# A change to a kernel

A Trainium2 kernel in Tile. Each change is traced through the code before it is run; then its result is given, and at the end why.

## The inputs

From the reference program:

~~~python
D_MODEL = 1024
BATCH = 1
SEQ = 256
DEPTH = 2
MEM_TOKENS = 256
N_BRANCH = 4
BRANCH_DIM = 512
CONV_DIM = 512
CONV_WIDTH = 3
DSA_HEADS = 8
DSA_HEAD_DIM = 64
IDX_HEADS = 8
IDX_DIM = 64
TOPK_MAX = 256
Q_BLOCK = 128
HG_HEADS = 4
HG_DK = 128
HG_DV = 128
HG_CHUNK = 64
MEM_HEADS = 4
MEM_HEAD_DIM = 128
ROPE_THETA = 500000.0
ROT_DIM = DSA_HEAD_DIM // 4
FFN_DIM = ((8 * D_MODEL // 3 + 255) // 256) * 256
EPS = 1e-6
SPLIT_SIZES = (CONV_DIM, CONV_DIM, CONV_DIM,
               DSA_HEADS * DSA_HEAD_DIM, DSA_HEAD_DIM, DSA_HEAD_DIM,
               IDX_HEADS * IDX_DIM, IDX_DIM, IDX_HEADS,
               HG_HEADS * HG_DK, HG_HEADS * HG_DK, HG_HEADS * HG_DV, HG_HEADS * HG_DV,
               MEM_HEADS * MEM_HEAD_DIM,
               N_BRANCH * D_MODEL)
IN_COLS = sum(SPLIT_SIZES)
GRID_W = 64
CTX_LEN = 256
CHUNK = GRID_W
N_EVEN = (DEPTH + 1) // 2
N_ODD = DEPTH // 2
GDN_HEADS = 4
GDN_DK = 128
GDN_DV = 128
GDN_QK = GDN_HEADS * GDN_DK
SHORT_CONV = 3
def setup_inputs(seed=0):
    out = dict(first_inputs(seed))
    for name, value in second_inputs(seed + 1).items():
        if name != "x":
            out[name + "_2"] = value
    return out
def setup_inputs(seed=0):
    import zlib
    import numpy as np
    out = dict(_drawn_inputs(seed))
    spreads = {}
    factors = {'dsa_q_norm': 8.0,
     'dsa_k_norm': 8.0,
     'hgrn_lower_bounds': 4.127,
     'hgrn_out_norm': 5.352,
     'mem_norm': 8.0,
     'mem_q_norm': 8.0,
     'mem_k_norm': 8.0,
     'ctx_2': 3.241,
     'c_ctx_2': 5.3,
     'mod_b_2': 3.051,
     'norm1_w_2': 8.0,
     'norm2_w_2': 8.0,
     'gdn_a_log_2': 3.087,
     'gdn_norm_w_2': 8.0,
     'gla_gate_w_2': 3.795,
     'gla_gate_b_2': 8.0,
     'gla_norm_w_2': 8.0,
     'hy_pos_w1_2': 4.086,
     'hy_pos_b1_2': 8.0,
     'hy_pos_w2_2': 3.466,
     'hy_pos_b2_2': 8.0,
     'hy_pos_w3_2': 3.66,
     'hy_pos_b3_2': 8.0,
     'hy_freq_2': 8.0,
     'hy_filt_out_2': 3.42,
     'final_norm_w_2': 2.803}
    for name, (base, spread) in spreads.items():
        noise = np.random.default_rng([zlib.crc32(name.encode()), seed]).standard_normal(out[name].shape)
        drawn = base * np.exp(spread * noise) if base else spread * noise
        out[name] = jnp.asarray(drawn.astype(out[name].dtype))
    for name, factor in factors.items():
        out[name] = (out[name] * factor).astype(out[name].dtype)
    return out
~~~

## The kernel

This version passes the check below. Parts that the changes do not touch are left out, as marked.

~~~python
import math
from contextlib import ExitStack, contextmanager
from itertools import chain
import numpy as np
import concourse.bass as bass
import concourse.tile as tile
from concourse import mybir
F32 = mybir.dt.float32
F32R = mybir.dt.float32r
I32 = mybir.dt.int32
U32 = mybir.dt.uint32
AF = mybir.ActivationFunctionType
OP = mybir.AluOpType
AX = mybir.AxisListType
D = 1024
S = 256
# ... lines 17 to 36 left out
def _constants():
# ... lines 38 to 40 left out
    lo = i % 64
    same = ch[:, None] == ch[None, :]
    parts = []
    def add(name, a):
        a = np.asarray(a, f).reshape(128, -1)
        o = sum(p.shape[1] for p in parts)
        CST_COLS[name] = (o, a.shape[1])
        parts.append(a)
    add("ident", np.eye(128))
    add("ones", np.ones((128, 128)))
    add("tri0", same & (i[:, None] <= i[None, :]))
# ... lines 52 to 57 stand in the diff
    neg = np.zeros((128, 256), f)
    neg[:, 128:] = np.where(i[None, :] <= i[:, None], 0.0, NEG)
    add("causal", neg)
    rot = np.zeros((128, 128), f)
    for r in range(2):
        for a in range(8):
            rot[64 * r + 8 + a, 64 * r + a] = -1.0
            rot[64 * r + a, 64 * r + 8 + a] = 1.0
    add("rot", rot)
    add("ind64", np.stack([ch == 0, ch == 1], 1))
    inv = (f(1.0) / (f(500000.0) ** (np.arange(0, 16, 2, dtype=f) / f(16)))).astype(f)
# ... lines 69 to 77 left out
def _constants2():
# ... lines 79 to 83 left out
    def add(name, a):
        a = np.asarray(a, f).reshape(128, -1)
        o = sum(p.shape[1] for p in parts)
        CST2_COLS[name] = (o, a.shape[1])
        parts.append(a)
# ... lines 89 to 94 left out
    for b in (16, 32):
        for d in range(2):
            half = (j // b) % 2
            cols = j[half == d]
            add(f"lm{b}_{d}", (cols[None, :] // (2 * b) == lo[:, None] // (2 * b)) & ((lo[:, None] // b) % 2 != d))
# ... lines 100 to 136 left out
for _name, _n in PARAMS:
    P_COLS[_name] = sum(max(abs(m), 1) for _, m in PARAMS[:len(P_COLS)])
NP = sum(max(abs(m), 1) for _, m in PARAMS)
# ... lines 140 to 152 left out
TILE_AT = {}
for _name, _tiles in TILES.items():
    _o = 0
    for _key, _pieces in _tiles:
        _n = sum(w for _, w in _pieces)
        TILE_AT[_name, _key] = (_o, _n)
        _o += ROWS.get(_name, D) * _n
def _unit(cols):
    return (KU, 256) if cols > 128 else (2 * KU, 128)
def layout(inputs):
    out = {}
    cols = []
    for name, n in PARAMS:
        v = inputs[name].reshape(-1)
        if n > 0:
            cols.append(v.reshape(n, 128))
        elif n < 0:
            cols.append(np.tile(v.reshape(-n, 64), (1, 2)))
        else:
            cols.append(np.concatenate([v, np.zeros(64, v.dtype)])[None])
    out["params"] = np.ascontiguousarray(np.concatenate(cols, 0).T)
    for name in ("x", "mem", "ctx_2"):
        out[name + "_T"] = np.ascontiguousarray(inputs[name][0].reshape(S, KT, 128).transpose(2, 1, 0)).reshape(128, KT * S)
    for name, tiles in TILES.items():
        w = inputs[name]
        w = w.reshape((-1,) + w.shape[-2:])
        parts = []
        for _, pieces in tiles:
            cut = [w[:, :, c:c + n] if c is not None else np.zeros(w.shape[:2] + (n,), w.dtype) for c, n in pieces]
            t = cut[0] if len(cut) == 1 else np.concatenate(cut, 2)
            step = 256 if name == "mod_w_2" else _unit(t.shape[2])[0] * 128
            for r in range(0, t.shape[1], step):
                u = t[:, r:r + step]
                u = u.reshape(u.shape[0], -1, 128, u.shape[2]).transpose(0, 2, 1, 3)
                parts.append(u.reshape(u.shape[0], -1))
# ... lines 188 to 191 left out
        self.tiles = tiles
# ... lines 193 to 196 left out
        self.h, self.l, self.n, self.pb, self.lp = h, l, n, pb, lp
class K:
# ... lines 199 to 201 left out
        self.bank, self.mmbank = "aux", "mm"
# ... lines 203 to 209 left out
        self.ps = es.enter_context(tc.tile_pool(name="ps", bufs=4, space=bass.MemoryType.PSUM))
# ... lines 211 to 225 left out
    def finish(self):
        for _ in self.bg or ():
# ... lines 228 to 233 left out
        return self.ps.tile([128, 512], F32, tag="mm", bufs=MMB, name="mm")
    def aux(self):
        return self.ps.tile([128, 512], F32, tag=self.bank, bufs=AXB[self.bank], name="aux")
    @contextmanager
    def banks(self, tag):
        was, self.bank = self.bank, tag
        yield
        self.bank = was
# ... lines 242 to 244 left out
        self.wpool, self.wb, self.mmbank, self.bank = lp, wb, bank, bank
        yield
        self.wpool, self.wb, self.mmbank, self.bank = was
    def c(self, name):
        o, n = CST_COLS[name]
        return self.cst[:, o:o + n]
    def setup(self):
        nc, A = self.nc, self.A
        self.cst = self.const.tile([128, CST.shape[1]], F32, name="cst")
        self.ident = self.c("ident")
        self.ones = self.c("ones")
# ... lines 256 to 264 left out
    def later(self, *dst):
        for t in dst:
# ... lines 267 to 279 left out
    def rstd(self, src, pt):
        nc = self.nc
        acc = None
        for k in range(KT):
# ... lines 284 to 289 left out
            if k >= NSQ - 1:
                for tb in range(2):
                    nc.tensor.matmul(pt[:, tb:tb + 1], sq[:, tb * 128:(tb + 1) * 128], self.ones[:, :1],
# ... lines 293 to 296 left out
    def rstd_bcast(self, src, r=None, bank="aux2"):
# ... lines 298 to 301 left out
        for tb in range(2):
            self.nc.tensor.matmul(pb[:, tb * 128:(tb + 1) * 128], r[:, tb:tb + 1].to_broadcast([128, 128]), self.ident,
                                  start=True, stop=True)
        return pb[:, :S]
    def ahead(self, src, g, lp, shift=None, parts=None):
# ... lines 307 to 309 left out
        if shift is not None:
            two = shift[:, :, None].to_broadcast([128, KT, 2])
            nc.vector.tensor_copy(uh[:, :, S:], two)
            nc.vector.tensor_tensor(ul[:, :, S:], two, uh[:, :, S:], OP.subtract)
# ... lines 314 to 317 left out
        return Ahead(uh, ul, n, lp.tile([128, S], F32, name="upb"), lp)
    def s_ahead(self, u, at, bank="mm", mws=((0, 128), (128, 128)), t=None):
# ... lines 320 to 336 left out
        for i, (p, (_, mw)) in enumerate(zip(ps, mws)):
# ... lines 338 to 341 left out
    def norm_ahead(self, u, src, bank="aux2"):
# ... lines 343 to 346 left out
    def norm_split(self, src, g, hh, hl, shift=None, r=None, bank="aux2", u=None):
# ... lines 348 to 360 left out
        self.nc.scalar.activation(hi, src, AF.Copy, scale=g)
        self.nc.vector.scalar_tensor_tensor(lo, src, g, hi, op0=OP.mult, op1=OP.subtract)
# ... lines 363 to 365 left out
    def weights(self, name, i, key, kt=KT):
        nc = self.nc
        units = {}
        o, cols = TILE_AT[name, key]
        src = self.A["t_" + name][i]
# ... lines 371 to 388 left out
        nc.tensor.matmul(ps, wh, xh, start=start, stop=False)
        nc.tensor.matmul(ps, wh, xl, start=False, stop=False)
        nc.tensor.matmul(ps, wl, xh, start=False, stop=stop)
    def s_tiles(self, ps, at, xh, xl, kt=KT, first=True, last=True, x0=0, mws=((0, 128), (128, 128)), k0=0):
# ... lines 393 to 462 left out
    def residual(self, k, ps, gcol=None):
# ... lines 464 to 469 left out
    def b1_setup(self):
# ... lines 471 to 496 left out
        for l in range(2):
            kv = self.b1_mem_kv(l, st, st, memh, meml, rm, None if l else ats)
# ... lines 499 to 540 left out
        for src, dst in ((lbv, lnlb), (oml, lnoml)):
# ... lines 542 to 565 left out
    def b1_mem_kv(self, l, lp, st, memh, meml, rm, at):
# ... lines 567 to 569 left out
        for i, ps in self.t_form("mem_w_kv", l, 0, 1024, memh, meml, at):
            dst = mk if i < 2 else mv
            for b in range(2):
                nc.scalar.activation(dst[:, b, (i % 2) * 256:(i % 2) * 256 + 256], ps[:, b * 256:(b + 1) * 256], AF.Copy,
                                     scale=rm[:, b:b + 1])
# ... lines 575 to 634 left out
    def br_b(self, l, hh, hl, lp, op):
# ... lines 636 to 640 left out
        for i, ps in self.s_form("w_in", l, O_DQ, 512, hh, hl):
# ... lines 642 to 648 left out
                    nc.tensor.matmul(pss[:, o:o + 2], sq[:, m, tb * 128:(tb + 1) * 128], self.c("ind64"), start=True,
                                     stop=True)
        at = self.weights("w_in", l, "k")
        ps = self.mm()
# ... lines 653 to 658 left out
            nc.tensor.matmul(pss[:, 16 + tb:17 + tb], sqk[:, tb * 128:(tb + 1) * 128], self.c("ind64")[:, 0:1],
                             start=True, stop=True)
# ... lines 661 to 671 left out
        at = self.weights("w_in", l, "v")
        ps = self.mm()
        self.s_tiles(ps, at, hh, hl, mws=((0, 72),))
# ... lines 675 to 684 left out
        for i, ps in self.s_form("w_in", l, O_IQ, 512, hh, hl):
# ... lines 686 to 691 left out
        for tb in range(2):
# ... lines 693 to 696 left out
            for jp in range(2):
                for u in range(2):
# ... lines 699 to 705 left out
                    nc.scalar.activation(rl[:, :, :ns], ps.rearrange("p (j s) -> p j s", j=2)[:, :, :ns], AF.Relu,
                                         scale=0.125)
# ... lines 708 to 723 left out
        for jp in range(2):
            py = self.aux()
            for u in range(2):
                r = slice(64 * u, 64 * u + 64)
                pT = lp.tile([128, 2, 2, S], F32, tag="bpT", bufs=2, name="bpT")
                for tb in range(2):
# ... lines 730 to 732 left out
                    pair = slice(hd[0], hd[1] + 1, 2)
# ... lines 734 to 739 left out
                    nc.vector.tensor_tensor(lv, ps.rearrange("p (j s) -> p j s", j=2)[:, :, :ns],
                                            bias[:, tb, None, :ns].to_broadcast(sh), OP.add)
# ... lines 742 to 744 left out
                    for jj, o in enumerate(hd):
                        nc.scalar.activation(lg[:, jj, :ns], lg[:, jj, :ns], AF.Exp, bias=nb[:, o:o + 1],
                                             scale=qs[:, o:o + 1], accum_out=sm[:, o:o + 1])
                    nc.vector.reciprocal(sm[:, pair], sm[:, pair])
                    nc.vector.tensor_tensor(lv, lv, sm[:, pair, None].to_broadcast(sh), OP.mult)
# ... lines 750 to 754 left out
                    nc.scalar.copy(pT[:, :, :tb + 1, tb * 128:(tb + 1) * 128],
# ... lines 756 to 762 left out
    def br_c(self, l, hh, hl, lp, op, first=None):
# ... lines 764 to 767 left out
    def br_c_pair(self, l, p, hh, hl, lp, bh, bl, first):
# ... lines 769 to 773 left out
        def silu2(dst, v):
            sg = lp.tile([128, 2, S], F32, tag="sg2", bufs=1, name="sg2")
            nc.scalar.activation(sg, v, AF.Tanh, scale=0.5)
            nc.vector.scalar_tensor_tensor(dst, sg, 1.0, v, op0=OP.add, op1=OP.mult)
        if first:
            z, hv = first
        else:
            z = lp.tile([128, 2, 256], F32, tag="cz", name="cz")
            hv = lp.tile([128, 2, 256], F32, name="chv")
            nc.scalar.copy(z, one(self.t_form("w_in", l, O_GF + c0, 256, hh, hl)))
            nc.scalar.copy(hv, one(self.t_form("w_in", l, O_GI + c0, 256, hh, hl)))
        hk = lp.tile([128, 2, 256], F32, name="chk")
        nc.scalar.activation(hk, z, AF.Sigmoid, scale=-1.0)
        lf = lp.tile([128, 2, 256], F32, name="clf")
        e = lp.tile([128, 2, 256], F32, name="ce")
        nc.vector.scalar_tensor_tensor(e, z, -1.0, z, op0=OP.mult, op1=OP.min)
        nc.scalar.activation(e, e, AF.Exp)
        nc.scalar.activation(e, e, AF.Ln, bias=1.0)
        nc.vector.scalar_tensor_tensor(lf, z, 0.0, e, op0=OP.min, op1=OP.subtract)
        if l == 1:
            lb = lp.tile([128, 3, 256], F32, name="clb")
            for i in range(3):
                nc.sync.dma_start(lb[:, i, :], self.lbd[i:i + 1, c0:c0 + 256].to_broadcast([128, 256]))
            def rows(i):
                return lb[:, None, i, :].to_broadcast([128, 2, 256])
            nc.vector.tensor_tensor(hk, hk, rows(0), OP.mult)
            nc.vector.tensor_tensor(lf, lf, rows(2), OP.add)
            nc.vector.tensor_tensor(z, lf, rows(1), OP.subtract)
            nc.vector.scalar_tensor_tensor(z, z, -1.0, z, op0=OP.mult, op1=OP.min)
            nc.scalar.activation(z, z, AF.Exp)
            nc.scalar.activation(z, z, AF.Ln, bias=1.0)
            nc.vector.tensor_tensor(lf, lf, rows(1), OP.max)
            nc.vector.tensor_tensor(lf, lf, z, OP.add)
# ... lines 807 to 810 left out
        e1 = lp.tile([128, 2, S], F32, name="ce1")
        e2 = lp.tile([128, 2, S], F32, name="ce2")
        e3 = lp.tile([128, 2, S], F32, name="ce3")
        ps = self.aux()
        for h in range(2):
            for tb in range(2):
                nc.tensor.matmul(ps[:, h * S + tb * 128:h * S + (tb + 1) * 128], lf[:, tb, h * 128:(h + 1) * 128],
# ... lines 818 to 821 left out
        nc.vector.tensor_tensor(e1.rearrange("p h (c t) -> p (h c) t", t=64), v, ref.to_broadcast([128, 8, 64]),
                                OP.subtract)
        nc.scalar.activation(e3, ps.rearrange(M2, m=2), AF.Exp)
        nc.scalar.activation(e2, e1, AF.Exp, scale=-1.0)
        nc.scalar.activation(e1, e1, AF.Exp)
        nc.vector.scalar_tensor_tensor(e1, e1, 0.5, hq, op0=OP.mult, op1=OP.mult)
        dl = lp.tile([128, 2, 4], F32, name="cdl")
        nc.vector.tensor_copy(dl, e3.rearrange("p h (c t) -> p h c t", t=64)[:, :, :, 63])
        nc.vector.scalar_tensor_tensor(e3, e3, 0.5, hq, op0=OP.mult, op1=OP.mult)
        ps = self.aux()
# ... lines 832 to 835 left out
        nc.vector.tensor_tensor(e2, e2, ps.rearrange(M2, m=2), OP.mult)
        ps = self.aux()
        for tb in range(2):
            nc.tensor.matmul(ps[:, tb * 256:(tb + 1) * 256], self.c("rev0"), lf[:, tb, :], start=True, stop=True)
        nc.scalar.activation(e, ps.rearrange(M2, m=2), AF.Exp)
        nc.vector.tensor_tensor(hk, hk, e, OP.mult)
        AT = lp.tile([128, 4, 64], F32, name="cAT")
        nc.vector.memset(AT, 0.0)
        ps = self.aux()
        for h in range(2):
            for c in range(4):
                u, tb = c % 2, c // 2
                o = (tb * 2 + h) * 64
                self.chunk_scores(ps, o, u, e2[:, h, c * 64:(c + 1) * 64], e1[:, h, c * 64:(c + 1) * 64], 0)
        self.masked(AT, ps[:, :256].rearrange("p (n t) -> p n t", t=64), 0)
        ST = lp.tile([128, 3, 2, 128], F32, name="cST")
        for c in range(3):
# ... lines 853 to 859 left out
            else:
                for h in range(2):
                    nc.vector.scalar_tensor_tensor(ST[:, c, h, :], ST[:, c - 1, h, :], dl[:, h, c:c + 1],
                                                   ps[:, h * 128:(h + 1) * 128], op0=OP.mult, op1=OP.add)
        on = lp.tile([128, 2, 256], F32, tag="cz", name="con")
        ss = lp.tile([128, 4], F32, name="css")
        for tb in range(2):
            po = self.aux()
            for h in range(2):
                for u in range(2):
                    c = 2 * tb + u
                    o = po[64 * u:64 * u + 64, h * 128:(h + 1) * 128]
                    nc.tensor.matmul(o, AT[64 * u:64 * u + 64, tb * 2 + h, :],
                                     hv[64 * u:64 * u + 64, tb, h * 128:(h + 1) * 128], start=True, stop=(c == 0))
                    if c:
                        nc.tensor.matmul(o, e3[:, h, c * 64:(c + 1) * 64], ST[:, c - 1, h, :], start=False, stop=True)
            nc.vector.tensor_copy(on[:, tb, :], po[:, :256])
# ... lines 877 to 882 left out
        ps = self.aux()
# ... lines 884 to 888 left out
        nc.vector.scalar_tensor_tensor(gg, ps.rearrange(M2, m=2), self.col("hgrn_out_norm", l), gg, op0=OP.mult,
                                       op1=OP.mult)
        self.tap(f"y_c{l}{p}", gg)
        self.split_scaled(gg, 0.5, bh[:, 2 * p:2 * p + 2, :], bl[:, 2 * p:2 * p + 2, :])
    def br_m(self, l, hh, hl, mkT, mv, lp, op):
# ... lines 894 to 896 left out
        for i, ps in self.s_form("w_in", l, O_MQ, 512, hh, hl):
# ... lines 898 to 900 left out
            nc.scalar.activation(q[:, 2 * i:2 * i + 2, :], v, AF.Copy, scale=self.col("mem_q_norm", l))
            for m in range(2):
                for tb in range(2):
                    o = tb * 4 + 2 * i + m
                    nc.tensor.matmul(pss[:, o:o + 1], sq[:, m, tb * 128:(tb + 1) * 128], self.ones[:, :1], start=True,
# ... lines 906 to 915 left out
        for h in range(4):
# ... lines 917 to 919 left out
            pair = slice(h, h + 5, 4)
# ... lines 921 to 928 left out
            for tb in range(2):
                o = tb * 4 + h
                nc.scalar.activation(p[:, tb, :], pv[:, tb, :], AF.Exp, bias=nb[:, o:o + 1], scale=qs[:, o:o + 1],
                                     accum_out=sm[:, o:o + 1])
            nc.vector.reciprocal(sm[:, pair], sm[:, pair])
            nc.vector.tensor_tensor(p, p, sm[:, pair, None].to_broadcast([128, 2, S]), OP.mult)
# ... lines 935 to 939 left out
            nc.scalar.copy(pT, pt.rearrange("p (b t) -> p b t", b=2))
# ... lines 941 to 946 left out
    def chunk_scores(self, ps, o, u, k, q, d):
        nc = self.nc
        full, part = (32, 0) if d == 0 else (0, 32)
        nc.tensor.matmul(ps[64 * u:64 * u + 64, o + full:o + full + 32], k, q[:, full:full + 32], start=True, stop=True)
        p = 64 * u + part
        nc.tensor.matmul(ps[p:p + 32, o + part:o + part + 32], k[:, part:part + 32], q[:, part:part + 32], start=True,
                         stop=True)
    def masked(self, dst, ps, d):
        nc = self.nc
        n = dst.shape[1]
        m = self.c(f"cm{d}").bitcast(U32)
        full, part = (32, 0) if d == 0 else (0, 32)
        nc.vector.copy_predicated(dst[:, :, full:full + 32], m[:, None, full:full + 32].to_broadcast([128, n, 32]),
                                  ps[:, :, full:full + 32])
        for u in range(2):
# ... lines 962 to 967 stand in the diff
        with self.pool(f"hp{l}") as hp:
            hh = hp.tile([128, KT, S], F32R, tag="hh", name="hh")
            hl = hp.tile([128, KT, S], F32R, tag="hl", name="hl")
            g = self.col("norm_mix", l * 8, 8)
            with self.pool(f"gp{l}") as gp:
                first = None
                if l:
                    first = [gp.tile([128, 2, 256], F32, tag="gate", bufs=2, name="gate") for _ in range(2)]
                    with self.pool("mu", "right") as up:
                        u = self.ahead(self.xT, g, up)
                        self.norm_ahead(u, self.xT)
                        for t, o in zip(first, (O_GF, O_GI)):
                            for _, ps in self.t_form("w_in", l, o, 256, u.h, u.l):
                                for tb in range(2):
                                    nc.scalar.activation(t[:, tb, :], ps[:, tb * 256:(tb + 1) * 256], AF.Copy,
                                                         scale=u.r[:, tb:tb + 1])
# ... lines 984 to 990 left out
                def lift(n, bh, bl, first=False, out=None):
                    gs = self.s_form("w_in", l, O_GATE + n * D, D, hh, hl)
                    ls = self.s_form("w_lift", l * 4 + n, 0, D, bh, bl, kt=4)
                    for (i, pg), (_, pl) in zip(gs, ls):
                        g = gp.tile([128, 512], F32, tag="gate", bufs=2, name="gate")
                        nc.scalar.activation(g, pg, AF.Tanh, scale=0.5)
# ... lines 997 to 1027 left out
            with self.pool("ff") as lp:
# ... lines 1029 to 1032 left out
                nc.scalar.copy(pb, self.rstd_bcast(self.xT))
# ... lines 1034 to 1039 left out
                self.ffn(hh, hl, l, "ffn_w_up", "ffn_w_up", FFN, "ffn_w_down", scale=pb)
# ... lines 1041 to 1043 left out
        two = "b2l0" in stages and "b1l1" in stages
# ... lines 1045 to 1057 left out
    def pick(self, r, n):
        return self.ident[:8, r:r + 1].to_broadcast([8, n])
    def mod_vec(self, i, vecs, blocks, lp):
        nc = self.nc
        w = self.A["t_mod_w_2"][i]
        for b in blocks:
            accs = [lp.tile([128, 512], F32, tag=f"macc{j}", bufs=1, name="macc") for j in range(len(vecs))]
            for k0 in range(0, KT, 2):
# ... lines 1066 to 1072 left out
                for k in range(2):
                    for acc, (cv, _) in zip(accs, vecs):
# ... lines 1075 to 1080 left out
            for acc, (_, out) in zip(accs, vecs):
                with self.banks("aux2"):
                    ps = self.aux()
                for m in range(4):
                    nc.tensor.matmul(ps[:, m:m + 1], acc[:, m * 128:(m + 1) * 128], self.ones[:, :1], start=True,
# ... lines 1086 to 1088 left out
    def gain(self, name, i, sc, dst):
        nc = self.nc
        nc.vector.scalar_tensor_tensor(dst, sc, 1.0, self.col(name, i * 8, 8), op0=OP.add, op1=OP.mult)
# ... lines 1092 to 1113 left out
    def conv3(self, ps, wcol, y):
        nc = self.nc
        nc.scalar.activation(y, ps, AF.Copy, scale=wcol(1))
        nc.vector.scalar_tensor_tensor(y[:, 1:], ps[:, :S - 1], wcol(0), y[:, 1:], op0=OP.mult, op1=OP.add)
        nc.vector.scalar_tensor_tensor(y[:, :S - 1], ps[:, 1:], wcol(2), y[:, :S - 1], op0=OP.mult, op1=OP.add)
    def conv3_pair(self, ps, wcol, y, lp):
        nc = self.nc
        t = [lp.tile([128, 2, S], F32, tag=f"c3{i}", name="c3") for i in range(2)]
        for m in range(2):
            for i, o in ((1, y), (0, t[0]), (2, t[1])):
                nc.scalar.activation(o[:, m, :], ps[:, m, :], AF.Copy, scale=wcol(i, m))
        nc.vector.tensor_tensor(y[:, :, 1:], y[:, :, 1:], t[0][:, :, :S - 1], OP.add)
        nc.vector.tensor_tensor(y[:, :, :S - 1], y[:, :, :S - 1], t[1][:, :, 1:], OP.add)
    def gla_proj(self, xh, xl, lat, lp, lt):
# ... lines 1128 to 1131 left out
        qT = None
        if lat:
            qT = lt.tile([128, 2, S], F32, name="lqT")
            nc.scalar.activation(qT, s_one(2064).rearrange(M2, m=2), AF.Copy, scale=0.125)
        kT = lt.tile([128, 2, S], F32, name="lkT")
        nc.scalar.copy(kT, s_one(2320).rearrange(M2, m=2))
        v = lp.tile([128, 2, 512], F32, tag="lv", name="lv")
        for i, ps in self.t_form("ab_w_in_2", 0, 2576, 512, xh, xl):
            nc.scalar.copy(v[:, :, i * 256:(i + 1) * 256], ps.rearrange("p (b n) -> p b n", b=2))
        return qT, kT, v
    def gla_gates(self, qT, kT, v, lat, smallT, lp, lt):
        nc, A = self.nc, self.A
        M2 = "p (m t) -> p m t"
        V2 = "p (c t) -> p c t"
        ktok = lt.tile([128, 2, 256], F32, name="lktok")
        ps = self.aux()
        for p in range(2):
            for b in range(2):
                nc.tensor.transpose(ps[:, b * 256 + p * 128:b * 256 + (p + 1) * 128], kT[:, p, b * 128:(b + 1) * 128],
                                    self.ident)
        nc.vector.tensor_copy(ktok, ps.rearrange(M2, m=2))
        gw = lt.tile([64, 256], F32, name="lgw")
        gwa, gba = A["gla_gate_w_2"], A["gla_gate_b_2"]
        for d in range(2):
# ... lines 1156 to 1161 stand in the diff
            gb = lt.tile([128, 256], F32, tag="lgb", name="lgb")
            nc.sync.dma_start(gb, bass.AP(tensor=gba.tensor, offset=gba.offset + d * 256, ap=[[0, 128], [1, 256]]))
            ps = self.aux()
            for b in range(2):
                nc.tensor.matmul(ps[:, b * 256:(b + 1) * 256], smallT[32 * d:32 * d + 16, b * 128:(b + 1) * 128],
                                 gw[32 * d:32 * d + 16, :], start=True, stop=True)
            nc.vector.tensor_tensor(la, ps.rearrange(M2, m=2),
                                    gb[:, None, :].to_broadcast([128, 2, 256]), OP.add)
            nc.vector.scalar_tensor_tensor(t, la, -1.0, la, op0=OP.mult, op1=OP.min)
# ... lines 1171 to 1224 stand in the diff
            kds.append(kd)
        return q3s, ATs, kds, dls
    def gla_scan(self, parts, v, lat, lp, states=None):
        nc = self.nc
        q3s, ATs, kds, dls = parts
        if lat:
            o = lp.tile([128, 2, 512], F32, name="lo")
            states = []
            for d in range(2):
                sd = lp.tile([128, 2, 2, 256], F32, name=f"lS{d}")
                nc.vector.memset(sd, 0.0)
                for r in range(2):
                    sv = self.std[64 * r:64 * r + 64, 2 + d, :].rearrange("p (a b) -> p a b", a=2)
# ... lines 1238 to 1272 stand in the diff
                        cols = slice(r * 128, (r + 1) * 128)
                        kv = ps[q, p * 256 + r * 128:p * 256 + (r + 1) * 128]
# ... lines 1275 to 1281 stand in the diff
        nc = self.nc
        n = len(first)
        tiles = ((i + n, ps) for i, ps in self.s_form("ab_w_in_2", 0, c0 + n * 256, 512 - n * 256, xh, xl))
        for i, ps in chain(enumerate(first), tiles):
            for m in range(2):
                k = 2 * i + m
                self.conv3(ps[:, m * S:(m + 1) * S], lambda j: self.col("ab_conv_w_2", j * 12 + w0 + k), y[:, k, :])
            v = y[:, 2 * i:2 * i + 2, :]
            sg = lp.tile([128, 2, S], F32, tag="dsg", bufs=1, name="dsg")
            nc.scalar.activation(sg, v, AF.Tanh)
            nc.vector.scalar_tensor_tensor(v, sg, 1.0, v, op0=OP.add, op1=OP.mult)
    def block_inverses(self, G, X, Y, lp):
        nc = self.nc
        sel = self.c2("odd")
        up = self.c2("upper")
        gv = G.rearrange("p d h b (i e t) -> p i t (d h b) e", i=2, e=2)
        B = lp.tile([128, 16, 16, 2], F32, tag="ivb", bufs=2, name="ivb")
        nc.scalar.activation(B, gv[:, 0], AF.Copy, scale=up[:, 0:1])
        for e in range(2):
            nc.vector.scalar_tensor_tensor(B[:, :, :, e], gv[:, 1, :, :, e], up[:, 1:2], B[:, :, :, e], op0=OP.mult,
                                           op1=OP.add)
        C = lp.tile([128, 16, 2, 16], F32, tag="ivc", bufs=2, name="ivc")
        def turn(dst, src):
            nc.vector.transpose(dst.rearrange("p a b c -> p (a b c)"), src.rearrange("p a b c -> p (a b c)"))
# ... lines 1306 to 1313 left out
        for j in range(1, 15):
            nc.vector.tensor_tensor(t, W[:, j:j + 1, :].to_broadcast(sh), W[:, :, j:j + 1].to_broadcast(sh), OP.mult)
            nc.vector.tensor_tensor(W, W, t, OP.add)
        nc.vector.tensor_tensor(W, W, eye, OP.add)
        for dst, src in ((X, W.rearrange("p a b -> p b a")), (Y, W)):
            C = lp.tile([128, 16, 2, 16], F32, tag="ivc", bufs=2, name="ivc")
            nc.scalar.activation(C[:, :, 0, :], src, AF.Copy, scale=sel[:, 0:1])
# ... lines 1321 to 1323 left out
            dv = dst.rearrange("p d n (i e t) -> p i t (d n) e", i=2, e=2)
            nc.scalar.activation(dv[:, 0], B, AF.Copy, scale=up[:, 0:1])
            nc.vector.tensor_scalar(dv[:, 1], B, up[:, 1:2], None, op0=OP.mult)
    def gdn(self, xh, xl, lat, gab, lp, states, side=None, vp=None, first=()):
# ... lines 1328 to 1336 left out
        kT = b0.tile([128, 4, S], F32, name="dkT")
        ss = lp.tile([128, 2, 4], F32, name="dss")
        ik = lp.tile([128, 2, 4], F32, name="dik")
        def keys():
            self.conv_tiles(512, 4, kT, xh, xl, b2, first)
            for b in range(2):
                ps = self.aux()
                for h in range(4):
                    nc.tensor.transpose(ps[:, h * 128:(h + 1) * 128], kT[:, h, b * 128:(b + 1) * 128], self.ident)
# ... lines 1346 to 1356 left out
        def values():
            vT = (vp or b2).tile([128, 4, S], F32, tag="lv", name="dvT")
            self.conv_tiles(1024, 8, vT, xh, xl, b2)
            for b in range(2):
# ... lines 1361 to 1363 left out
                nc.vector.tensor_tensor(vtok[:, b, :].rearrange(H4, h=4), ps.rearrange(H4, h=4),
                                        ik[:, b, :, None].to_broadcast([128, 4, 128]), OP.mult)
        if not lat:
# ... lines 1367 to 1377 left out
        nc.scalar.activation(al[:, 0, :], al[:, 0, :], AF.Exp)
# ... lines 1379 to 1382 left out
        nc.vector.tensor_tensor(g, gab[:, :, 0:8], al[:, None, 1, :].to_broadcast(bc8), OP.add)
        nc.vector.scalar_tensor_tensor(gt, g, -1.0, g, op0=OP.mult, op1=OP.min)
        nc.scalar.activation(gt, gt, AF.Exp)
        nc.scalar.activation(gt, gt, AF.Ln, bias=1.0)
        nc.vector.scalar_tensor_tensor(g, g, 0.0, gt, op0=OP.max, op1=OP.add)
        nc.vector.scalar_tensor_tensor(g, g, -1.0, al[:, None, 0, :].to_broadcast(bc8), op0=OP.mult, op1=OP.mult)
        nc.scalar.activation(beta, gab[:, :, 8:16], AF.Tanh, scale=0.5)
# ... lines 1390 to 1393 left out
        if lat:
# ... lines 1395 to 1398 left out
        rows = b2.tile([8, 2, 2, S], F32, name="drows")
        pt = self.aux()
        for d in range(2):
            ps = self.aux()
            for b in range(2):
                nc.tensor.matmul(ps[:8, b * 128:(b + 1) * 128], g[:, b, :], self.c(f"tri{d}"), start=True, stop=True)
            nc.vector.tensor_copy(rows[:, d, 0, :], ps[:8, :S])
            rv = rows[:, d, 0, :].rearrange("p (c t) -> p c t", t=64)
            li = 63 if d == 0 else 0
            nc.vector.tensor_tensor(rows[:, d, 1, :].rearrange("p (c t) -> p c t", t=64),
                                    rv[:, :, li:li + 1].to_broadcast([8, 4, 64]), rv, OP.subtract)
            for a in range(2):
                for b in range(2):
                    o = ((a * 2 + b) * 2 + d) * 8
                    nc.tensor.transpose(pt[:, o:o + 8], rows[:, d, a, b * 128:(b + 1) * 128], self.ident[:8, :8])
# ... lines 1414 to 1418 left out
        nc.scalar.activation(ge.rearrange("p a b d h -> p (a b d h)"), gc.rearrange("p a b d h -> p (a b d h)"), AF.Exp)
# ... lines 1420 to 1424 left out
        ps = self.aux()
        for d in range(2):
            li = 63 if d == 0 else 0
            rl = rows[:, d, 0, :].rearrange("p (c t) -> p c t", t=64)[:, :, li]
# ... lines 1429 to 1432 left out
        nc.scalar.activation(glb.rearrange("p d h c -> p (d h c)"), ps[:, :32], AF.Exp)
        G = b1.tile([128, 2, 4, 2, 64], F32, name="dG")
        for d in range(2):
            rv = rows[:, d, 0, :].rearrange("p (b u t) -> p b u t", b=2, u=2)
            for hp in range(2):
# ... lines 1438 to 1444 left out
                for hh in range(2):
                    h = 2 * hp + hh
                    for b in range(2):
                        o = hh * 128 + b * 64
                        nc.vector.scalar_tensor_tensor(G[:, d, h, b, :], ps[:, o:o + 64], gc[:, 0, b, d, h:h + 1],
                                                       self.c2(f"neg{d}"), op0=OP.subtract, op1=OP.min)
        Gf = G.rearrange("p d h b t -> p (d h b t)")
        nc.scalar.activation(Gf, Gf, AF.Exp)
        for d in range(2):
            for b in range(2):
                nc.vector.tensor_tensor(G[:, d, :, b, :], G[:, d, :, b, :],
                                        wn[:, b, d, :, None].to_broadcast([128, 4, 64]), OP.mult)
        if lat:
            qT = lp.tile([128, 4, S], F32, name="dqT")
            self.conv_tiles(0, 0, qT, xh, xl, b2)
            pq = self.aux()
            for h in range(4):
                sq = b2.tile([128, S], F32, tag="dsq", bufs=2, name="dsq")
                nc.scalar.square(sq, qT[:, h, :])
                for b in range(2):
                    nc.tensor.matmul(pq[:, b * 4 + h:b * 4 + h + 1], sq[:, b * 128:(b + 1) * 128], self.ones[:, :1],
# ... lines 1466 to 1472 left out
            for h in range(4):
                for c in range(4):
                    u, b = c % 2, c // 2
                    o = (h * 2 + b) * 64
                    nc.tensor.matmul(ps[64 * u:64 * u + 64, o:o + 64], kT[:, h, c * 64:(c + 1) * 64],
                                     qT[:, h, c * 64:(c + 1) * 64], start=True, stop=True)
# ... lines 1479 to 1481 left out
        ps = self.aux()
        for h in range(4):
            for c in range(4):
                u, b = c % 2, c // 2
                o = (h * 2 + b) * 64
                nc.tensor.matmul(ps[64 * u:64 * u + 64, o:o + 64], kT[:, h, c * 64:(c + 1) * 64],
                                 kT[:, h, c * 64:(c + 1) * 64], start=True, stop=True)
# ... lines 1489 to 1491 left out
        if lat:
            values()
        es2.close()
        with self.pool("inv", side) as ip:
# ... lines 1496 to 1501 left out
            for bs in (16, 32):
                for d in range(2):
# ... lines 1504 to 1508 left out
                    def mask(h):
                        return self.c2(f"lm{bs}_{h}").bitcast(U32).rearrange("p (m b) -> p m b", b=bs)[:, None, :, :] \
                            .to_broadcast(sh)
                    p1 = self.aux()
                    for n in range(8):
                        for u in range(2):
                            r = slice(64 * u, 64 * u + 64)
                            nc.tensor.matmul(p1[r, n * 32:(n + 1) * 32], gv[r, n, :], xv[r, n], start=True, stop=True)
                    nc.scalar.copy(tv, blocks(p1, 0))
                    p2 = self.aux()
                    for n in range(8):
                        for u in range(2):
                            r = slice(64 * u, 64 * u + 64)
                            nc.tensor.matmul(p2[r, n * 32:(n + 1) * 32], T[r, d, n, :], yv[r, n], start=True, stop=True)
                    nc.vector.copy_predicated(yv, mask(1 - d), blocks(p2, 0))
# ... lines 1524 to 1530 left out
        for d in range(2):
            for b in range(2):
                nc.vector.tensor_tensor(kd[:, d, b, :].rearrange(H4, h=4), ktok[:, b, :].rearrange(H4, h=4),
                                        kw[:, b, d, :, None].to_broadcast([128, 4, 128]), OP.mult)
        nge = b3.tile([128, 2, 2, 4], F32, name="dnge")
        nc.vector.tensor_scalar(nge, ge[:, 0], -1.0, None, op0=OP.mult)
        if lat:
            o = lp.tile([128, 2, 512], F32, tag="dktok", name="do")
            states = []
# ... lines 1540 to 1543 left out
        seen = set()
        for n in range(4):
            for d in range(2):
# ... lines 1547 to 1549 left out
                src, dst = (states[d][:, n % 2], states[d][:, 1 - n % 2]) if lat else (states[d], states[d])
# ... lines 1551 to 1596 left out
        for b in range(2):
            po = self.aux()
# ... lines 1599 to 1610 left out
        at = self.weights("ab_w_in_2", 0, "s")
# ... lines 1612 to 1642 left out
        for i, ps in self.s_form("ab_w_in_2", 0, goff, 512, xh, xl):
# ... lines 1644 to 1697 left out
    def b2_layer0(self, beside):
        nc, tc, A = self.nc, self.tc, self.A
        with self.pool("l0") as hp, self.pool("fl", "right") as fp:
# ... lines 1701 to 1703 left out
            with ExitStack() as el, ExitStack() as eg:
# ... lines 1705 to 1715 left out
                lt = eg.enter_context(self.pool("l0b1", "right"))
# ... lines 1717 to 1761 left out
    def rsplit(self, shape, src, lp, tag, bufs=1):
# ... lines 1763 to 1791 left out
    def fill(self, n, bank="mm"):
# ... lines 1793 to 1795 left out
    def filters(self, lp):
# ... lines 1797 to 1806 left out
        for n in range(2):
            for q in range(4):
# ... lines 1809 to 1839 left out
                dst = self.spec[:, n * 2 + q // 2, :].rearrange("p (i f n) -> p i f n", i=2, f=2)
# ... lines 1841 to 1843 left out
    def long_conv(self, n, q, z, lp, gate=None):
# ... lines 1845 to 1958 left out
        two = "b2l0" in stages or "b2l1" in stages
        self.setup()
        es = ExitStack()
        self.two, self.p2 = two, None
# ... lines 1963 to 2016 left out
~~~

## The check

Each version is built for the chip and then run in the instruction-level simulator with its race detector on. The run must end, and the outputs must be finite and agree with the reference within bounds. A version can fail by a data race, a semaphore race, a deadlock, NaN or inf, wrong values, a read of memory that it has not written, or a refusal by the build. The simulator fills memory that was never written with NaN and refuses most reads of bytes that still belong to an earlier tile. Tile gives a tile its slot at its first write; tiles of one tag take their slots in the order in which the code first writes them, while other ready work may be reordered; a deadlock over slots is found when the kernel is built.

## Change 1, to the kernel above

~~~diff
--- before.py
+++ after.py
@@ -52,6 +52,10 @@
     add("tri1", same & (i[:, None] >= i[None, :]))
     add("rev0", same & (i[:, None] > i[None, :]))
     add("rev1", same & (i[:, None] < i[None, :]))
+    add("up0", i[:, None] <= i[None, :])
+    add("up1", i[:, None] >= i[None, :])
+    add("rest0", i[:, None] > i[None, :])
+    add("rest1", i[:, None] < i[None, :])
     j = np.arange(64)
     add("cm0", lo[:, None] <= j[None, :])
     add("cm1", lo[:, None] >= j[None, :])
@@ -962,6 +966,13 @@
             r = slice(64 * u + part, 64 * u + part + 32)
             nc.vector.copy_predicated(dst[r, :, part:part + 32], m[r, None, part:part + 32].to_broadcast([32, n, 32]),
                                       ps[r, :, part:part + 32])
+    def pairs(self, dst, ps, px, d):
+        nc = self.nc
+        n = dst.shape[1]
+        nc.vector.copy_predicated(dst, self.c(f"tri{d}").bitcast(U32)[:, None, :].to_broadcast([128, n, 128]),
+                                  ps[:, :n * 128].rearrange("p (n t) -> p n t", n=n))
+        r = slice(64 * d, 64 * d + 64)
+        nc.scalar.copy(dst[r, :, 64 * (1 - d):64 * (2 - d)], px[r, :n * 64].rearrange("p (n t) -> p n t", n=n))
     def b1_layer(self, l, beside=None):
         nc, A, tc = self.nc, self.A, self.tc
         self.rate = RATES[1]
@@ -1156,6 +1167,9 @@
             nc.sync.dma_start(gw[32 * d:32 * d + 16, :], gwa[0, d])
         R = 1.0 / 16
         q3s, ATs, kds, dls = [], [], [], []
+        if lat:
+            e2w = lt.tile([128, 2, 2, S], F32, name="le2w")
+            nc.vector.memset(e2w, 0.0)
         for d in range(2):
             la = lt.tile([128, 2, 256], F32, tag="lla", name="lla")
             t = lt.tile([128, 2, 256], F32, tag="le1", name="llt")
@@ -1171,54 +1185,81 @@
             nc.scalar.activation(t, t, AF.Exp)
             nc.scalar.activation(t, t, AF.Ln, bias=1.0)
             nc.vector.scalar_tensor_tensor(la, la, 0.0, t, op0=OP.min, op1=OP.subtract)
-            dl = lp.tile([128, 2, 4], F32, name=f"ldl{d}")
+            dl = lp.tile([128, 2, 2], F32, name=f"ldl{d}")
             dls.append(dl)
             if lat:
                 ps = self.aux()
                 for p in range(2):
                     for b in range(2):
                         nc.tensor.matmul(ps[:, p * S + b * 128:p * S + (b + 1) * 128],
-                                         la[:, b, p * 128:(p + 1) * 128], self.c(f"tri{d}"), start=True, stop=True)
+                                         la[:, b, p * 128:(p + 1) * 128], self.c(f"up{d}"), start=True, stop=True)
                 cv = ps.rearrange(V2, t=64)
+                cb = ps.rearrange(V2, t=128)
                 ri = 32 if d == 0 else 31
                 ref = lt.tile([128, 8, 1], F32, tag="lref", name="lref")
                 nc.vector.tensor_copy(ref, cv[:, :, ri:ri + 1])
+                mid = lt.tile([128, 4, 1], F32, tag="lmid", name="lmid")
+                nc.vector.tensor_copy(mid, cb[:, :, 63 + d:64 + d])
                 e1 = lt.tile([128, 2, S], F32, tag="le1", name="le1")
-                e2 = lt.tile([128, 2, S], F32, tag="le2", name="le2")
                 e3 = lp.tile([128, 2, S], F32, name=f"le3{d}")
+                f = lt.tile([128, 4, 128], F32, tag="lf", name="lf")
                 nc.vector.tensor_tensor(e1.rearrange("p a (c t) -> p (a c) t", t=64), cv,
                                         ref.to_broadcast([128, 8, 64]), OP.subtract)
+                nc.vector.tensor_tensor(f, cb, mid.to_broadcast([128, 4, 128]), OP.subtract)
                 nc.scalar.activation(e3, ps.rearrange(M2, m=2), AF.Exp, scale=R)
-                nc.scalar.activation(e2, e1, AF.Exp, scale=-R)
+                c64 = "p a (c h t) -> p h (a c) t"
+                for w in range(2):
+                    nc.scalar.activation(e2w[:, w].rearrange(c64, h=2, t=32)[:, w],
+                                         e1.rearrange(c64, h=2, t=32)[:, w], AF.Exp, scale=-R)
                 nc.scalar.activation(e1, e1, AF.Exp, scale=R)
+                fs, fq = slice(64 * d, 64 * d + 64), slice(64 * (1 - d), 64 * (2 - d))
+                nc.scalar.activation(f[:, :, fs], f[:, :, fs], AF.Exp, scale=-R)
+                nc.scalar.activation(f[:, :, fq], f[:, :, fq], AF.Exp, scale=R)
                 nc.vector.tensor_tensor(e1, e1, qT, OP.mult)
-                nc.vector.tensor_tensor(e2, e2, kT, OP.mult)
-                li = 63 if d == 0 else 0
-                nc.vector.tensor_copy(dl, e3.rearrange("p a (c t) -> p a c t", t=64)[:, :, :, li])
+                for w in range(2):
+                    v2 = e2w[:, w].rearrange(c64, h=2, t=32)[:, w]
+                    nc.vector.tensor_tensor(v2, v2, kT.rearrange(c64, h=2, t=32)[:, w], OP.mult)
+                for t, z in ((fs, kT), (fq, qT)):
+                    nc.vector.tensor_tensor(f[:, :, t], f[:, :, t],
+                                            z.rearrange("p a (b t) -> p (a b) t", t=128)[:, :, t], OP.mult)
+                li = 127 if d == 0 else 0
+                nc.vector.tensor_copy(dl, e3.rearrange("p a (b t) -> p a b t", t=128)[:, :, :, li])
                 nc.vector.tensor_tensor(e3, e3, qT, OP.mult)
                 q3s.append(e3)
-                AT = lp.tile([128, 8, 64], F32, name=f"lAT{d}")
+                AT = lp.tile([128, 8, 128], F32, name=f"lAT{d}")
                 nc.vector.memset(AT, 0.0)
+                pa = [self.aux() for _ in range(2)]
+                for p in range(2):
+                    for b in range(2):
+                        for r in range(2):
+                            g, w = p * 2 + b, slice(64 * r, 64 * r + 64)
+                            t = slice(b * 128, (b + 1) * 128)
+                            o = pa[r][:, g * 128:(g + 1) * 128]
+                            nc.tensor.matmul(o, e2w[w, d, p, t], e1[w, p, t], start=True, stop=False)
+                            h = slice(32 * (1 - d), 32 * (2 - d))
+                            nc.tensor.matmul(o.rearrange("p (c t) -> p c t", t=64)[:, :, h], e2w[w, 1 - d, p, t],
+                                             e1[w, p, t].rearrange("p (c t) -> p c t", t=64)[:, :, h], start=False,
+                                             stop=True)
+                px = self.aux()
+                for p in range(2):
+                    for b in range(2):
+                        for r in range(2):
+                            g, w = p * 2 + b, slice(64 * r, 64 * r + 64)
+                            nc.tensor.matmul(px[:, (r * 4 + g) * 64:(r * 4 + g + 1) * 64], f[w, g, :], f[w, g, fq],
+                                             start=True, stop=True)
                 for r in range(2):
-                    pa = self.aux()
-                    for p in range(2):
-                        for c in range(4):
-                            u, b = c % 2, c // 2
-                            o = (p * 2 + b) * 64
-                            self.chunk_scores(pa, o, u, e2[64 * r:64 * r + 64, p, c * 64:(c + 1) * 64],
-                                              e1[64 * r:64 * r + 64, p, c * 64:(c + 1) * 64], d)
-                    self.masked(AT[:, r * 4:r * 4 + 4, :], pa[:, :256].rearrange(V2, t=64), d)
+                    self.pairs(AT[:, r * 4:r * 4 + 4, :], pa[r], px[:, r * 256:(r + 1) * 256], d)
                 ATs.append(AT)
             else:
                 ps = self.aux()
                 for p in range(2):
                     for b in range(2):
-                        nc.tensor.matmul(ps[:, p * 4 + b * 2:p * 4 + b * 2 + 2], la[:, b, p * 128:(p + 1) * 128],
-                                         self.c("ind64"), start=True, stop=True)
-                nc.scalar.activation(dl.rearrange("p a c -> p (a c)"), ps[:, :8], AF.Exp, scale=R)
+                        nc.tensor.matmul(ps[:, p * 2 + b:p * 2 + b + 1], la[:, b, p * 128:(p + 1) * 128],
+                                         self.ones[:, :1], start=True, stop=True)
+                nc.scalar.activation(dl.rearrange("p a b -> p (a b)"), ps[:, :4], AF.Exp, scale=R)
             ps = self.aux()
             for b in range(2):
-                nc.tensor.matmul(ps[:, b * 256:(b + 1) * 256], self.c(f"rev{d}"), la[:, b, :], start=True, stop=True)
+                nc.tensor.matmul(ps[:, b * 256:(b + 1) * 256], self.c(f"rest{d}"), la[:, b, :], start=True, stop=True)
             kd = lp.tile([128, 2, 256], F32, name=f"lkd{d}")
             nc.scalar.activation(kd, ps.rearrange(M2, m=2), AF.Exp, scale=R)
             nc.vector.tensor_tensor(kd, kd, ktok, OP.mult)
@@ -1238,35 +1279,31 @@
                     nc.sync.dma_start(sd[64 * r:64 * r + 64, 0, :, r * 128:(r + 1) * 128],
                                       sv[:, :, r * 128:(r + 1) * 128])
                 states.append(sd)
-        seen = set()
-        for n in range(4):
+        for n in range(2):
             for d in range(2):
-                c = n if d == 0 else 3 - n
-                u, b = c % 2, c // 2
-                rows = slice(64 * u, 64 * u + 64)
+                b = n if d == 0 else 1 - n
                 if lat:
-                    src, dst = states[d][:, n % 2], states[d][:, 1 - n % 2]
+                    src, dst = states[d][:, n], states[d][:, 1 - n]
                     po = self.aux()
                     for p in range(2):
-                        reg = po[rows, p * 256:(p + 1) * 256]
-                        nc.tensor.matmul(reg, q3s[d][:, p, c * 64:(c + 1) * 64], src[:, p, :], start=True, stop=False)
+                        reg = po[:, p * 256:(p + 1) * 256]
+                        nc.tensor.matmul(reg, q3s[d][:, p, b * 128:(b + 1) * 128], src[:, p, :], start=True, stop=False)
                         for r in range(2):
-                            nc.tensor.matmul(reg[:, r * 128:(r + 1) * 128], ATs[d][rows, r * 4 + p * 2 + b, :],
-                                             v[rows, b, (2 * p + r) * 128:(2 * p + r + 1) * 128], start=False,
+                            nc.tensor.matmul(reg[:, r * 128:(r + 1) * 128], ATs[d][:, r * 4 + p * 2 + b, :],
+                                             v[:, b, (2 * p + r) * 128:(2 * p + r + 1) * 128], start=False,
                                              stop=(r == 1))
-                    if c in seen:
-                        nc.vector.tensor_tensor(o[rows, b, :], o[rows, b, :], po[rows, :], OP.add)
+                    if n == 0:
+                        nc.vector.tensor_copy(o[:, b, :], po)
                     else:
-                        nc.vector.tensor_copy(o[rows, b, :], po[rows, :])
-                    seen.add(c)
-                    if n == 3:
+                        nc.vector.tensor_tensor(o[:, b, :], o[:, b, :], po, OP.add)
+                    if n == 1:
                         continue
                 else:
                     src = dst = states[d]
                 ps = self.aux()
                 for p in range(2):
-                    nc.tensor.matmul(ps[:, p * 256:(p + 1) * 256], kds[d][rows, b, p * 128:(p + 1) * 128],
-                                     v[rows, b, p * 256:(p + 1) * 256], start=True, stop=True)
+                    nc.tensor.matmul(ps[:, p * 256:(p + 1) * 256], kds[d][:, b, p * 128:(p + 1) * 128],
+                                     v[:, b, p * 256:(p + 1) * 256], start=True, stop=True)
                 for r in range(2):
                     for p in range(2):
                         q = slice(64 * r, 64 * r + 64)
@@ -1275,7 +1312,7 @@
                         if not lat and n == 0:
                             nc.vector.tensor_copy(dst[q, p, cols], kv)
                         else:
-                            nc.vector.scalar_tensor_tensor(dst[q, p, cols], src[q, p, cols], dls[d][q, p, c:c + 1], kv,
+                            nc.vector.scalar_tensor_tensor(dst[q, p, cols], src[q, p, cols], dls[d][q, p, b:b + 1], kv,
                                                            op0=OP.mult, op1=OP.add)
         return o if lat else None
     def conv_tiles(self, c0, w0, y, xh, xl, lp, first=()):
~~~

### Trace

1. Hunks in order.
- `_constants`: four new 128-column constants `up0`, `up1`, `rest0`, `rest1`, triangles over 128 tokens; `cst` grows by 2 KiB per partition.
- `pairs`: new; VectorE `copy_predicated` from `ps`, ScalarE copy from `px`, both into `dst`.
- `gla_gates` head: `e2w` [128,2,2,256], 4 KiB, zeroed once.
- `gla_gates` body: `dl` becomes [128,2,2]; cumulative sums over 128 tokens; new `mid`, `f` (2 KiB); `le2` removed (2 KiB); `AT` doubles to 4 KiB per direction; two `pa` tiles and `px` taken from `self.aux()` together; the context branch uses `ones`.
- `gla_scan` loop: two trips of 128 tokens, full-partition matmuls, copy or add chosen by `n`.
- State update: index `dls[d][q, p, b:b + 1]`.

2. Constants. `self.c` reads offsets from `CST_COLS`, so the shift of `cm0` and later columns is followed. `tri0`, `tri1` remain for `pairs` and `gdn`.

3. Who writes `e2w` before its first read? `nc.vector.memset(e2w, 0.0)` covers it. Each direction rewrites `e2w[:, w]` only at 32-half `h = w` of each 64-chunk, so the other half stays zero for d=1. The exponent reads `e1` before `activation(e1, e1, AF.Exp, scale=R)` on the same engine, a dependency Tile tracks. The view has free dims (8, 32), with a and c merging since 256 = 4·64.

4. Score matmuls into `pa[r]`, d=0, g=0..3, columns g·128. The first matmul has keys in half 0 against all 128 queries, start=True. The second has keys in half 1 against `h = slice(32, 64)` of each chunk, start=False, where the first just set the bits, so it adds. The next g starts only after g has stopped; by the Trainium skill, "PSUM — Partial Sum Buffer", a start clears bits and leaves data. For d=1 the keys are half 1 first, then half 0 against `slice(0, 32)`, which matches `tri1` (key ≥ query). Row tile r=0 goes to `pa[0]` and r=1 to `pa[1]`, two live tiles and so two banks.

5. Can the wider products produce inf or NaN that reaches `AT`? Cross-chunk entries of `pa` are products of two finite factors with different references; `tri{d}` includes `same`, so `copy_predicated` drops them. Zero rows of `e2w` multiply `e1`, which is finite while |e1|/16 stays under about 88 over 32 tokens, the same span as before the change. A masked product could overflow only with a total exponent near 88, meaning gate logits averaging about −22 over 64 tokens. The magnitudes are not printed, so this stays possible and unproven.

6. `f`, d=0: `mid` is the sum at token 63, `fs` = 0:64 gets exp(−R(cum−mid)), with cum−mid ≥ 0, and `fq` = 64:128 gets exp(R(cum−mid)), with cum−mid ≤ 0; both are at most 1. For d=1 `mid` is token 64 of the reverse sum, `fs` = 64:128, `fq` = 0:64, with the same bound. The index g = p·2+b equals `(a b)` of `kT` and the order of `cb`. In `pairs`, rows `slice(64 * d, 64 * d + 64)` are the key rows and the columns are `fq`: the off-diagonal block, disjoint from the predicated write's true entries.

7. The `px` matmuls. `px = self.aux()` is one tile [128,512] fp32, 2 KiB per partition, exactly one bank. The loop runs `for r in range(2)` innermost with `w = slice(64 * r, 64 * r + 64)`:
- trip p=0,b=0,r=0: `f[0:64, 0, :]` against `f[0:64, 0, fq]`, K=64 from partition 0, output columns 0:64, partitions 0..127.
- trip r=1: `f[64:128, 0, :]`, K=64 from partition 64, output columns 256:320, partitions 0..127.
- middle trip g=2: columns 128:192, then 384:448.
- last trip g=3: columns 192:256, then 448:512.
Both operands of r=1 start at partition 64. The Trainium skill, "TensorE: Matmul & The Clock Gate", ties the row tile to the operands' start partition and shows matmuls of different row groups running at once, a few ns apart; start and end in program order do not prevent overlap. So consecutive trips are writes from different row tiles into one bank, on all four quadrants.

8. Does anything separate those two writes? The Trainium skill, "PSUM — Partial Sum Buffer", states that different row tiles cannot access one bank at the same time, that software must synchronise them, and that the collision goes by bank and quadrant even at disjoint columns. Here the r=0 and r=1 writes share no columns, so no data dependency joins them, and Tile gives two TensorE instructions queue order only. No instruction stands between them. The removed code took `pa = self.aux()` inside `for r in range(2)`, one bank per row tile; the passing loop into `p1[r, n * 32:(n + 1) * 32]` sends each row tile to its own partitions, hence other quadrants. The `px` pair has neither separation: an unordered bank conflict at the first two trips, for d=0.

9. Slots. `pa[0]`, `pa[1]`, `px` are first written in that order; `pairs` for r=0 reads `pa[0]` and `px`. The predicated copy that frees `pa[0]` does not read `px`, so with two slots `px` can take the slot of `pa[0]`. With a single slot, `pa[1]`'s first write precedes later writes of `pa[0]` in the code, but those later writes do not depend on `pa[1]` and may be reordered ahead of it. `AXB` and the current bank tag are left out.

10. Readers of one bank: the two ScalarE copies both read `px`, the VectorE copies read `pa[r]`. `ps` is read by both engines, which Tile serialises within a tensor.

11. `gla_scan`. Trips (n,d): (0,0) b=0 copy, (0,1) b=1 copy, (1,0) b=1 add, (1,1) b=0 add. Each half of `o` is copied before it is added to. In `po`, p=0 starts and stops before p=1 starts, all at K=128. State slot 0 is read at n=0, slot 1 is written on the diagonal blocks, and its other blocks keep the memset zeros. In the context branch n=0 copies and n=1 scales by `dl[..., b]`, written from `ps[:, :4]` at columns p·2+b. `kd` from `rest{d}` spans the 128-token block, consistent with `li = 127 if d == 0 else 0`.

12. Space. Growth is about 10 KiB per partition (2 + 4 + 2 − 2 + 4); the pool totals are left out, so no sum can be formed.

13. Weighing. The arithmetic, initialisation and accumulation flags close. A refusal for space or a slot deadlock would come earlier but rests on unprinted lines; overflow in masked scores is only possible. The `px` conflict of steps 7 and 8 follows from printed lines on every schedule, since the r=0 and r=1 matmuls are adjacent on TensorE. The forecast is a PSUM bank conflict reported as a data race.

Verdict before the run: it fails with a data race (chance of passing: 10 in 100).

### Result

The version failed with a data race.

~~~text
PsumBankConflict: PSUM bank conflict (core 0): PE WRITE(aux_16831) and the earlier PE WRITE(aux_16831) both use PSUM bank 7, partitions 0-31, and nothing orders them: the earlier instruction is PE instruction #10565 and engine PE is only synchronized with PE instructions through #10546. PSUM collision: two Tensor Engine matmuls from different row tiles (stationary operands at SBUF partitions 0 and 64, tiling mode 64x128) write the same PSUM bank quadrant (partitions 0-127 and 0-127) without ordering. The PE array runs different row tiles of one tiling mode concurrently; on trn2 this is NRT error 1004 (PSUM_COLLISION) at 4 or more fp32 columns per matmul and silently wrong sums at 1-2 columns.
Prior Instruction I-16832 :  PE Matmult wait:S[DVE_49]>=1795 out=[dt.float32@aux_16831_set:[[512, 128], [1, 64]]] in=[dt.float32@lf_16795_set+64:[[512, 64], [1, 64]], dt.float32@lf_16795_set:[[512, 64], [1, 128]]] start_tensor_calc=True stop_tensor_calc=True tile_size=(64, 128) tile_position=(0, 0) 
Current Instruction I-16833 :  PE Matmult out=[dt.float32@aux_16831_set+256:[[512, 128], [1, 64]]] in=[dt.float32@lf_16795_set+32832:[[512, 64], [1, 64]], dt.float32@lf_16795_set+32768:[[512, 64], [1, 128]]] start_tensor_calc=True stop_tensor_calc=True tile_size=(64, 128) tile_position=(64, 0) 
~~~

## Trying a fix

Steps 7 and 8 found this fault: I-16832 (SBUF partition 0, columns 0:64) and I-16833 (partition 64, columns 256:320) are the first two `px` trips, both in bank 7. A repair must supply one `px` bank per row tile; taking it inside an outer `r` loop does so.

~~~diff
--- before.py
+++ after.py
@@ -1241,13 +1241,12 @@
                                              e1[w, p, t].rearrange("p (c t) -> p c t", t=64)[:, :, h], start=False,
                                              stop=True)
-                px = self.aux()
-                for p in range(2):
-                    for b in range(2):
-                        for r in range(2):
+                for r in range(2):
+                    px = self.aux()
+                    for p in range(2):
+                        for b in range(2):
                             g, w = p * 2 + b, slice(64 * r, 64 * r + 64)
-                            nc.tensor.matmul(px[:, (r * 4 + g) * 64:(r * 4 + g + 1) * 64], f[w, g, :], f[w, g, fq],
+                            nc.tensor.matmul(px[:, g * 64:(g + 1) * 64], f[w, g, :], f[w, g, fq],
                                              start=True, stop=True)
-                for r in range(2):
-                    self.pairs(AT[:, r * 4:r * 4 + 4, :], pa[r], px[:, r * 256:(r + 1) * 256], d)
+                    self.pairs(AT[:, r * 4:r * 4 + 4, :], pa[r], px, d)
                 ATs.append(AT)
             else:
~~~

Each `px` now holds products of one row tile in columns 0:256, exactly what `pairs` reads. A second live `px` has another bank; a reused slot waits for its readers. SBUF use is unchanged, and one more PSUM tile per direction is requested. The two predicated copies release `pa` without needing `px`, so a slot deadlock looks unlikely. Wrong values or a masked overflow hidden by the race remain the main risk, smaller than the evidence for a pass. Chance of passing: 84 in 100.

The patched version passed the check.

The pass confirms one bank per row tile, with finite values in bounds; the patched version was not run on a chip. The fault is cured: a `px` in another bank is independent, and a reused slot waits for its readers. The try's "must" was too strict: one `px` bank per row tile is a repair, but a completion wait between writes from different row tiles would separate them too. The forecast on slots guessed at the left-out `AXB`. No other printed place needs mending.

## Why change 1 failed

The deciding rule stands in the message and in the Trainium skill, "PSUM — Partial Sum Buffer": different row tiles of one tiling mode must not write one bank quadrant at once, and software has to separate them. The removed code was protected by `pa = self.aux()` inside `for r in range(2)`, one bank per row tile.

A chip would be harmed: page and message agree on error 1004 at 4 or more fp32 columns, and these matmuls write 64 (chip: not run).

The trace in hindsight. Steps 7 and 8 decided it, and both hold. Step 5 is false in one figure, "about −22 over 64 tokens": in the first score matmul the keys' exponential in `e2w` (before `kT`) is at most 1, and in the second the queries' exponential in `e1` (before `qT`) is at most 1, so a positive exponent spans at most 32 tokens and 88 needs gate logits averaging about −44 over them. Steps 9 and 12 rested on left-out lines; the build completed, so there was no slot deadlock or space refusal, and the patched version also builds with one more `aux` tile per direction. Step 5 left the magnitudes open; the patched version keeps those lines with finite outputs on these inputs.

To carry over. When a change puts matmuls from different row tiles, such as those whose operands start at partitions 0 and 64, into one PSUM tile, check whether their outputs share a bank quadrant. Disjoint columns do not separate row tiles; separate live tiles, different output quadrants or a wait for the earlier write's completion do.
